# A change to a kernel

A Trainium2 kernel in raw Bass. Each change is traced through the code before it is run; then its result is given, and at the end why.

## The inputs

From the reference program:

~~~python
D_MODEL = 1024
BATCH = 1
SEQ = 512
DEPTH = 1
HEAD_DIM = 64
A_HEADS = 8
A_KV_HEADS = 2
IDX_HEADS = 8
IDX_DIM = 64
TOPK_MAX = 256
B_HEADS = 8
B_KV_HEADS = 2
WINDOW = 128
Q_BLOCK = 128
D_FF = 4 * D_MODEL
ROPE_THETA = 10000.0
RMS_EPS = 1e-6
LN_EPS = 1e-6
A_Q = A_HEADS * HEAD_DIM
A_KV = A_KV_HEADS * HEAD_DIM
IDX_Q = IDX_HEADS * IDX_DIM
B_Q = B_HEADS * HEAD_DIM
B_KV = B_KV_HEADS * HEAD_DIM
SPLIT_SIZES = (A_Q, A_KV, A_KV, IDX_Q, IDX_DIM, IDX_HEADS, B_Q, B_KV, B_KV, D_MODEL, D_MODEL)
D_IN = sum(SPLIT_SIZES)
GLA_HEADS = 4
GLA_DK = 64
GLA_DV = 128
GLA_KEY_W = GLA_HEADS * GLA_DK
GLA_VAL_W = GLA_HEADS * GLA_DV
GLA_GATE_RANK = 16
GLA_GATE_NORMALIZER = 16.0
GLA_CHUNK = 64
POOL_GROUPS = 4
POOL_WINDOWS = (2, 4, 8, 16)
POOL_W = D_MODEL // 2
POOL_GW = POOL_W // POOL_GROUPS
IN_WIDTHS = (GLA_KEY_W, GLA_KEY_W, GLA_VAL_W, GLA_VAL_W, GLA_GATE_RANK, POOL_W, D_MODEL, D_MODEL)
D_IN_2 = sum(IN_WIDTHS)
N_GROUPS = 4
EXPERTS_PER_GROUP = 8
TOP_K_IN_GROUP = 2
def setup_inputs(seed=0):
    out = dict(first_inputs(seed))
    for name, value in second_inputs(seed + 1).items():
        if name != "x":
            out[name + "_2"] = value
    return out
def setup_inputs(seed=0):
    import zlib
    import numpy as np
    out = dict(_drawn_inputs(seed))
    spreads = {}
    factors = {'idx_k_norm_b': 3.016,
     'sinks': 6.735,
     'b_router_group_2': 2.918,
     'b_router_expert_2': 4.677}
    for name, (base, spread) in spreads.items():
        noise = np.random.default_rng([zlib.crc32(name.encode()), seed]).standard_normal(out[name].shape)
        drawn = base * np.exp(spread * noise) if base else spread * noise
        out[name] = __import__('jax').numpy.asarray(drawn.astype(out[name].dtype))
    for name, factor in factors.items():
        out[name] = (out[name] * factor).astype(out[name].dtype)
    return out
~~~

## The kernel

This version passes the check below. Parts that the changes do not touch are left out, as marked.

~~~python
from contextlib import ExitStack
import concourse.bass as bass
from concourse import mybir
F32 = mybir.dt.float32
F32R = mybir.dt.float32r
I32 = mybir.dt.int32
ALU = mybir.AluOpType
ACT = mybir.ActivationFunctionType
AX = mybir.AxisListType.X
P = 128
L = 512
D = 1024
NT, NK = L // P, D // P
HD, HEADS, REP = 64, 8, 4
TOPK = 128
FF = 4 * D
QUARTERS = FF // D
DV, GH, CHUNK = 128, 4, 64
NCH = L // CHUNK
WINDOWS = (2, 4, 8, 16)
NG, EPG, NE, DE = 4, 8, 32, 256
ROWS = 64
# ... lines 23 to 31 stand in the diff
    return q if q < EXTRA_AT else PAIRS if q == EXTRA_AT else q - 1
def places_of(q):
    return (2 * q, 2 * q + 1) if q < EXTRA_AT else (2 * q,) if q == EXTRA_AT else (2 * q - 1, 2 * q)
def unit_of(n):
    return n // 2 if n <= 2 * EXTRA_AT else (n + 1) // 2
# ... lines 37 to 42 left out
ATT_SCALE = HD ** -0.5
W_SCALE = HEADS ** -0.5 * HD ** -0.5
CONST_COLS = {}
_at = 0
for _name, _n in (("ident", P), ("before", P), ("causal", P), ("earlier", P), ("pair_causal", P),
                  ("cos", L), ("sin", L), ("cos_tok", NT * 32), ("sin_tok", NT * 32),
                  ("inv_count", 4 * 16), ("iota", P), ("down4", NG), ("down8", EPG), ("row_id", 2 * NT)):
    CONST_COLS[_name] = (_at, _at + _n)
    _at += _n
CONST_WIDTH = _at
RING = 4
# ... lines 54 to 57 left out
N_CHUNKS = C_OUT2 + NK
# ... lines 59 to 123 left out
def gated_blocks(nc, A, out):
    sems, stack = {}, ExitStack()
    def S(name):
        if name not in sems:
            sems[name] = stack.enter_context(nc.semaphore(name))
        return sems[name]
    with stack:
        base = nc.sbuf_base() if callable(nc.sbuf_base) else nc.sbuf_base
        base = -(-base // 64) * 64
        def place(name, shape, offset, dt=F32):
            return nc.alloc_sbuf_tensor_at(name, shape, dt, offset=offset)
        def words(shape):
            n = 4
            for s in shape[1:]:
                n *= s
            return -(-n // 32) * 32
        def lay(at, *tensors):
            made = []
            for name, shape, *dt in tensors:
                made.append(place(name, shape, at, *dt))
                at += words(shape)
            return (*made, at)
# ... lines 146 to 164 left out
        route_at = top - sum(words(x) for x in ([P, 2, HD], *[[P, 2 * NT, HEADS]] * 4, [P, NK, L]))
        wr, brt, route_end = lay(route_at, ("wr", [P, NK, NG + NE]), ("brt", [P, NG + NE]))
        assert route_end <= top - words([P, NK, L])
        raw, whi, wlo, a_at = lay(top, ("raw", [P, RING, D]), ("whi", [P, RING, D], F32R),
                                  ("wlo", [P, RING, D], F32R))
        actA_hi, actA_lo, b_at = lay(a_at, ("actA_hi", [P, NK, L], F32R), ("actA_lo", [P, NK, L], F32R))
        actB_hi, actB_lo, s_at = lay(b_at, ("actB_hi", [P, NK, L], F32R), ("actB_lo", [P, NK, L], F32R))
        pbuf, pT, o_n, _ = lay(a_at, ("pbuf", [P, 3, L]), ("pT", [P, 2, L]), ("o_n", [P, 2, L]))
        x_tok, _ = lay(b_at, ("x_tok", [P, NT, D]))
        iqT, score, rel, ik_s, ikn, ikrope, ikt, ikT, _ = lay(
            b_at, ("iqT", [P, 4, L]), ("score", [P, NT - 1, L]), ("rel", [P, 4, L]), ("ik_s", [P, L]),
            ("ikn", [P, NT, HD]), ("ikrope", [P, NT, 2 * HD]), ("ikt", [P, 4, NT * 32]), ("ikT", [P, L]))
        sg, aqT, bqT, akT, bkT, bv_tok, end1 = lay(
            s_at, ("sg", [P, 2, NK, L]), ("aqT", [P, 4, L]), ("bqT", [P, 4, L]), ("akT", [P, 2, L]),
            ("bkT", [P, 2, L]), ("bv_tok", [P, NT, P]))
        av_tok = place("av_tok", [P, NT, P], v_tok_a_at)
        rot, rt1, vT, _ = lay(s_at, ("rot", [P, 2, L]), ("rt1", [P, L]), ("vT", [P, 2, L]))
        mixb, mixt, _ = lay(s_at + words([P, 2, NK, L]), ("mixb", [P, 2, L]), ("mixt", [P, 2, L]))
        relu_u, u_sq, ytmp, _ = lay(s_at, ("relu_u", [P, 2, L]), ("u_sq", [P, 2, L]), ("ytmp", [P, L]))
# ... lines 184 to 186 left out
        sg2, qdec, gv_tok, rsil, rsf, ssum2, go, end2 = lay(
            s_at, ("sg2", [P, 2, NK, L]), ("qdec", [P, 2, L]), ("gv_tok", [P, NT, GH * DV]),
            ("rsil", [P, GH, L]), ("rsf", [P, L]), ("ssum2", [P, L]), ("go", [P, L]))
        qs, ks, kend, pool_t, _ = lay(s_at, ("qs", [P, 2, L]), ("ks", [P, 2, L]), ("kend", [P, 2, L]),
                                      ("pool_t", [P, 2, L]))
        diff, alow, wal, pw, rs_o, dec, _ = lay(
            s_at + words([P, NK, L]), ("diff", [P, 4, L]), ("alow", [16, L]), ("wal", [16, 2 * P]),
            ("pw", [P, 4, P]), ("rs_o", [P, L]), ("dec", [P, 2, NCH]))
        gvT = place("gvT", [P, GH, L], s_at + words([P, 18, L]) + words([P, NT, GH * DV]))
        o_s, rs_h = (ssum2, go), (rs_o, rsf)
        half = words([P, 4, L])
        zs = place("zs", [P, 2, L], a_at)
        az = place("az", [P, 2, L], a_at + half // 2)
        kend_tok = place("kend_tok", [P, NT, 2 * P], a_at)
        gst = place("gst", [P, 2, NCH, DV], a_at + half)
        cs = place("cs", [P, 2, L], a_at + 2 * half)
        kdec = place("kdec", [P, 2, L], a_at + 2 * half + half // 2)
# ... lines 204 to 219 stand in the diff
        assert temps_end <= end3
        xeT, hidT, _ = lay(low_at, ("xeT", [P, 2, NK, P]), ("hidT", [P, 2, DE]))
        tabi, over_n, steps64, over_at, _ = lay(low_at + words([P, 2, NK, P]) + words([P, 2, DE]),
                                       ("tabi", [P, 2, COLS], I32), ("over_n", [1, 32], I32), ("steps64", [P, 8]),
                                       ("over_at", [P, 2], I32))
        slotv = place("slotv", [P, 2, COLS], route_at)
        gfin = place("gfin", [P, D], base + 4 * CONST_COLS["cos"][0])
# ... lines 227 to 233 stand in the diff
        bank = [stack.enter_context(nc.psum_tensor(f"bank{i}", [P, L], F32)) for i in range(RING)]
        side = [stack.enter_context(nc.psum_tensor(f"side{i}", [P, L], F32)) for i in range(4)]
        jobs = job_table()
        x_rows = nc.dram_tensor("x_rows", [L, D], F32).ap()
        y2_rows = nc.dram_tensor("y2_rows", [2 * L, D], F32).ap()
# ... lines 239 to 251 left out
        hi_made, lo_made, chunk_done, chunk_freed = S("hi_made"), S("lo_made"), S("chunk_done"), S("chunk_freed")
# ... lines 253 to 258 left out
        def for_overflow(e, over, block_of):
            with e.If(over > 1):
# ... lines 261 to 270 left out
        def _(sp):
# ... lines 272 to 274 left out
            def load_chunk(c, wait, *views):
                if wait is not None:
# ... lines 277 to 339 left out
            def load_gate_up(n, e, loaded):
                at_ = slice(e, e + 1) if isinstance(e, int) else bass.ds(e, 1)
                for h, v in enumerate((wg_v, wu_v)):
                    sp.dma_start(gu[n][:, h:h + 1, :, :].rearrange("p h j n -> p h (j n)"), v[:, at_, :])\
                      .then_inc(loaded, 16)
            def load_down(n, e, loaded):
                at_ = slice(e, e + 1) if isinstance(e, int) else bass.ds(e, 1)
                sp.dma_start(dn[n][:, :, :].rearrange("p (o j) n -> p o (j n)", o=1), wd_v[:, at_, :])\
                  .then_inc(loaded, 16)
            def gate_up(n):
                if expert_at(n) is not None:
                    load_gate_up(n % GU_BUFS, expert_at(n), S(f"gu_in{n % GU_BUFS}"))
                    return
                sp.wait_ge(S("over_ready"), 1)
                extra.append(sp.value_load(over_n[0:1, 1:2], min_val=0, max_val=NE - 1))
                load_gate_up(n % GU_BUFS, extra[0], S(f"gu_in{n % GU_BUFS}"))
            def down(n):
                load_down(n % D_BUFS, extra[0] if expert_at(n) is None else expert_at(n), S(f"down_in{n % D_BUFS}"))
# ... lines 358 to 361 left out
            for m in range(RING):
                load_out2(m)
            sp.wait_ge(chunk_freed, C_OUT2)
            gate_up(0)
# ... lines 366 to 398 stand in the diff
                sp.wait_ge(S("over_free"), i)
                e = sp.value_load(over_n[0:1, bass.ds(i + 1, 1)], min_val=0, max_val=NE - 1)
                load_gate_up(GU_OVER, e, S("over_in"))
                load_down(D_OVER, e, S("over_in"))
            for_overflow(sp, over, overflow)
            for j in range(2):
                sp.wait_ge(S(f"scattered{j}"), 16 * LAST_E // 2)
            for i in range(NT):
                sp.dma_start(y2[:, i, :, :], y2_rows.rearrange("(k t p) n -> t p k n", k=2, p=P)[i])\
                  .then_inc(S(f"y2_in{i}"), 16)
            for i in range(NT):
                sp.wait_ge(S("final_out"), i + 1)
                sp.dma_start(out[i * P:(i + 1) * P, :], y2[:, i, 1, :]).then_inc(S("stored"), 16)
            sp.wait_ge(S("stored"), 16 * NT)
        @block.gpsimd
        def _(pool):
            def second_part(slot, wait):
                pool.wait_ge(hi_made, wait)
                nc.gpsimd.tensor_tensor(wlo[:, slot, :], raw[:, slot, :], whi[:, slot, :].bitcast(F32),
                                        ALU.subtract).then_inc(lo_made, 1)
            with pool.Fori(0, N_CHUNKS // RING) as i:
                for u in range(RING):
# ... lines 421 to 427 stand in the diff
                pool.indirect_dma_start(xe[:, n, :], None, x_rows, bass.IndirectOffsetOnAxis(ap=rows, axis=0),
                                        bounds_check=row_bound, oob_is_err=False).then_inc(done, 16)
            def scatter(n, slots, done):
                pool.indirect_dma_start(y2_rows, bass.IndirectOffsetOnAxis(ap=slots, axis=0), ye[:, n, :], None,
                                        bounds_check=slot_bound, oob_is_err=False).then_inc(done, 16)
            for q in range(X_BUFS):
                gather(q, tabi[:, 1, column(q):column(q) + 1], S(f"gathered{q}"))
            pool.wait_ge(S("slots_ready"), 1)
            pool.wait_ge(S("y_zeroed"), 16 * 2 * NT)
            over = None
            for q in range(LAST_E):
                pool.wait_ge(S("y_made"), q + 1)
                scatter(q % 2, tabi[:, 0, column(q):column(q) + 1], S(f"scattered{q % 2}"))
                n = q + X_BUFS
                if n < UNITS_E:
                    if n == EXTRA_AT:
                        pool.wait_ge(S("over_listed"), 1)
                    gather(n % X_BUFS, tabi[:, 1, column(n):column(n) + 1], S(f"gathered{n % X_BUFS}"))
                elif over is None:
                    over = over_count(pool)
            def overflow(i):
# ... lines 449 to 452 left out
                gather((LAST_E - 1) % X_BUFS, over_at[:, 1:2], S("over_gathered"))
# ... lines 454 to 458 left out
            pool.wait_ge(S("scattered1"), 16 * LAST_E // 2)
            for_overflow(pool, over, overflow)
            for n in range(X_BUFS):
                pool.wait_ge(S(f"gathered{n}"), 16 * ((LAST_E - n) // X_BUFS + 1))
        def side_of(name):
            return side[jobs.at[name] % 4]
        def out_bank(c):
            return bank[c % RING]
        def tail_bank(i, n):
            return (side[0], side[1], side[2], side[3], bank[0], bank[1], bank[2], bank[3])[2 * i + n]
# ... lines 469 to 481 left out
        def _(act):
            chain = Chain(act, S("act_step"))
            a = nc.scalar.activation
            def first_part(c):
# ... lines 486 to 488 left out
                if c >= RING:
                    act.wait_ge(chunk_done, c - RING + 1)
                a(whi[:, c % RING, :], raw[:, c % RING, :], ACT.Copy).then_inc(hi_made, 1)
# ... lines 492 to 520 left out
            for c in range(C_IN, C_IN + 17):
                first_part(c + AHEAD)
                if c in ROPED:
                    r = ROPED.index(c)
                    act.wait_ge(chunk_done, c + 1)
                    if r >= 2:
                        act.wait_ge(S("roped"), r - 1)
                    for q in range(4):
                        other = 32 * (q ^ 1)
                        ins = a(rot[32 * q:32 * q + 32, r % 2, :], out_bank(c)[other:other + 32, :], ACT.Copy,
                                scale=-1.0 if q % 2 == 0 else 1.0)
# ... lines 532 to 535 left out
                if c == 12:
# ... lines 537 to 541 left out
                    a(ikT[:, :], side_of("ik_t")[:, :], ACT.Copy).then_inc(side_freed["act"], 1)
# ... lines 543 to 627 left out
            for j in range(2):
                act.wait_ge(S("decay_summed"), j + 1)
                a(az[:, j, :], cs[:, j, :], ACT.Exp, scale=1.0 / 16.0).then_inc(S("decays"), 1)
                a(zs[:, j, :], cs[:, j, :], ACT.Exp, scale=-1.0 / 16.0).then_inc(S("decays"), 1)
            for j in range(2):
                act.wait_ge(S("decay_left"), j + 1)
                a(cs[:, j, :], cs[:, j, :], ACT.Exp, scale=1.0 / 16.0).then_inc(S("decays"), 1)
            for h in range(GH):
                wait_job(act, ("gv_tok", h))
                a(gv_tok[:, :, h * DV:(h + 1) * DV], side_of(("gv_tok", h))[:, :].rearrange("p (t f) -> p t f", f=DV),
                  ACT.Copy).then_inc(side_freed["act"], 1)
# ... lines 639 to 646 left out
            for j in range(2):
                wait_job(act, ("kend_tok", j))
                a(kend_tok[:, :, j * P:(j + 1) * P], side_of(("kend_tok", j))[:, :].rearrange("p (t f) -> p t f", f=P),
                  ACT.Copy).then_inc(side_freed["act"], 1)
            def gate(c):
# ... lines 652 to 656 left out
            for c in range(C_IN2 + 17, C_IN2 + 21):
                gate(c)
# ... lines 659 to 661 left out
            for h in range(GH):
                wait_job(act, ("o", h))
                a(sq[:, 0, :], side_of(("o", h))[:, :], ACT.Square).then_inc(S("o_squares"), 1)
                gate(C_IN2 + 21 + h)
# ... lines 666 to 673 left out
                wait_freed(act, ("pool", g))
                split_first("branch2", actA_hi, 4 + g, diff[:, g, :], None)
            for c in range(C_IN2 + 25, C_IN2 + 33):
                gate(c)
# ... lines 678 to 686 stand in the diff
                    rows_out(m - 1)
                act.wait_ge(chunk_freed, C_OUT2 + m + 1)
                squares(m, xT[:, m, :], None, "sq4_made", "sum4_added")
            nc.scalar.preload_act_table_set("natural_log_exp_and_others")
# ... lines 691 to 723 stand in the diff
                act.wait_ge(S("over_gate_up_done"), i)
                nc.scalar.copy(over_v[:, 0:1], slotv[:, 0, bass.ds(i + PAIRS, 1)]).then_inc(S("over_scale_set"), 1)
                act.wait_ge(S("over_scale_set"), i)
                a(hid[:, 1, :].rearrange("s (j q) -> s q j", j=2), bank[1][:, 0:DE].rearrange("s (q j) -> s q j", j=2),
                  ACT.Silu, scale=over_v[:, 0:1]).then_inc(S("over_silu_made"), 1)
# ... lines 729 to 735 stand in the diff
                chain(a(xe[:, n % X_BUFS, :], y2[:, n, 0, :], ACT.Square, accum_out=gw[:, 12, n:n + 1]))
                guess(gw[:, 12, n:n + 1], 10 + n, gw[:, 13, n:n + 1], D, gw[:, 14, n:n + 1], False)
        @block.vector
        def _(dve):
# ... lines 740 to 742 left out
            def refine(src, dst=None, width=D, tmp=None, tmp2=None, freed=None, made=None):
                dst = rs[:, :] if dst is None else dst
                tmp = nt0[:, :] if tmp is None else tmp
                tmp2 = ssum[:, :] if tmp2 is None else tmp2
# ... lines 747 to 752 left out
            def second(stage, hi, lo, k, src, gain):
                dve.wait_ge(S(f"hi_{stage}"), k + 1)
                first = hi[:, k, :].bitcast(F32)
                if gain is None:
# ... lines 757 to 760 left out
            def add_squares(n, m, total=None, made="sq_made", added="sum_added"):
                total = ssum if total is None else total
# ... lines 763 to 779 left out
            chain(v.tensor_tensor(const("cos"), const("cos"), rs[:, :], ALU.mult))
            chain(v.tensor_tensor(const("sin"), const("sin"), rs[:, :], ALU.mult))
            def take(c, dst, by=None):
                dve.wait_ge(chunk_done, c + 1)
# ... lines 784 to 788 left out
                chain(v.tensor_tensor(rt1[:, :], out_bank(c)[:, :], const("cos"), ALU.mult), chunk_freed)
# ... lines 790 to 860 left out
            for s in range(STEPS):
# ... lines 862 to 864 left out
                if s % 8 == 7 and s >= 15:
# ... lines 866 to 868 left out
                    cols = slice(qt * P, (qt + 1) * P)
# ... lines 870 to 873 left out
                if s < UNITS:
# ... lines 875 to 885 left out
                    chain(v.tensor_tensor_reduce(
                        out=pbuf[:, s % 3, 0:nk * P], in0=side_of(("logits", s))[:, 0:nk * P], in1=bias,
                        scale=ATT_SCALE, scalar=-3.0e38, op0=ALU.add, op1=ALU.max,
# ... lines 889 to 909 left out
            def mix(first, stage, gates, hi, lo, gates_before):
                for m in range(NK + 1):
                    if m < NK:
                        c = first + m
                        dve.wait_ge(chunk_done, c + 1)
# ... lines 915 to 925 left out
            for m in range(NK + 1):
                if m < NK:
                    dve.wait_ge(chunk_done, C_OUT + m + 1)
# ... lines 929 to 932 left out
            for q in range(QUARTERS):
                up = C_MLP + 2 * NK * q
                for m in range(NK + 1):
                    if m < NK:
                        dve.wait_ge(chunk_done, up + m + 1)
# ... lines 938 to 945 left out
                for m in range(NK + 1):
                    c = up + NK + m
                    if m < NK:
                        dve.wait_ge(chunk_done, c + 1)
# ... lines 950 to 1030 left out
            def gate(c):
# ... lines 1032 to 1064 left out
            for m in range(NK):
                dve.wait_ge(chunk_done, C_OUT2 + m + 1)
# ... lines 1067 to 1103 left out
            picks8 = picks[:, :, :].rearrange("p k (t e) -> p (k t) e", e=NE)
            ids8 = const("row_id")
            every = lambda x, w: x.unsqueeze(2).broadcast_to([P, 2 * NT, w])
            chain(v.tensor_tensor(placed[:, :, 0, :], picks8, every(ids8, NE), ALU.mult))
# ... lines 1108 to 1114 left out
            place_of = side[3][:, 0:NT * NE]
            chain(v.tensor_tensor(prod[:, :, :], place_of.unsqueeze(1).broadcast_to([P, 2, NT * NE]), picks[:, :, :], ALU.mult))
            chain(v.tensor_reduce(pos[:, :], prod[:, :, :].rearrange("p k (t e) -> p (k t) e", e=NE), AX, ALU.add))
            rows64 = const("iota")[:, 0:ROWS]
            for k in range(2):
                eight = slice(NT * k, NT * (k + 1))
                chain(v.tensor_tensor(at_row[:, eight, :], rows64.unsqueeze(1).broadcast_to([P, NT, ROWS]),
                                      pos[:, eight].unsqueeze(2).broadcast_to([P, NT, ROWS]), ALU.is_equal), S("picks_placed"))
# ... lines 1123 to 1128 left out
            chain(v.tensor_tensor(placed[:, :, 1:3, :], picks8.unsqueeze(2).broadcast_to([P, 2 * NT, 2, NE]),
                                  vals[:, :, 1:3].unsqueeze(3).broadcast_to([P, 2 * NT, 2, NE]), ALU.mult), S("values_placed"))
            def list_rows(table, rows, cols, n, rows_made, slots_made):
# ... lines 1132 to 1135 left out
                chain(v.tensor_tensor(tabi[rows, 1, cols], slot, back, ALU.add), rows_made)
                chain(v.tensor_copy(tabi[rows, 0, cols], slot), slots_made)
                if slots_made is not None:
# ... lines 1139 to 1143 left out
                                          gw[:, 9, :].unsqueeze(2).broadcast_to([P, NT, P]), ALU.is_equal), S("hot_made"))
            ALL_ROWS, LOW_ROWS, FIRST, EXTRA = slice(0, P), slice(0, ROWS), slice(0, PAIRS), slice(PAIRS, COLS)
            dve.wait_ge(S("table_full"), 1)
            list_rows(bank[1][:, 0:PAIRS], ALL_ROWS, FIRST, PAIRS, S("rows_ready"), S("slots_ready"))
# ... lines 1148 to 1157 stand in the diff
                                    g_rows[:, js].unsqueeze(2).broadcast_to([P, 4, P]), ALU.mult).then_inc(S("xe_t_made"), 1)
            def hidden(j, scale, made):
                dve.wait_ge(S("silu_made"), made)
                h = hid[:, j, :].rearrange("s (j q) -> s q j", j=2)
                v.scalar_tensor_tensor(h, bank[j][:, DE:].rearrange("s (q j) -> s q j", j=2), scale, h, ALU.mult, ALU.mult)\
                    .then_inc(S("hid_made"), 1)
            def y_out(j, n_x, gate, down_done, scattered, scatters):
# ... lines 1165 to 1176 stand in the diff
                extra, upto, before = (prod[:, 0, NE * n:NE * (n + 1)] for n in range(1, 4))
                chain(v.tensor_scalar(cnt, side[3][:, NT * NE:NT * NE + NE], -1.0, None, ALU.add))
                chain(v.tensor_tensor(cmp_[:, :, :], cnt.unsqueeze(2).broadcast_to([P, NE, 7]),
                                      steps64[:, 0:7].unsqueeze(1).broadcast_to([P, NE, 7]), ALU.is_ge))
                chain(v.tensor_reduce(extra, cmp_[:, :, :], AX, ALU.add))
                chain(v.tensor_tensor_scan(upto, ones[:, 0:NE], extra, 0.0, ALU.mult, ALU.add))
                chain(v.tensor_tensor(before, upto, extra, ALU.subtract))
                below = at_row[0:1, :, :].rearrange("p a b -> p (a b)").rearrange("p (o e) -> p o e", e=NE)
                chain(v.tensor_tensor(below, upto[0:1, :].unsqueeze(1).broadcast_to([1, OVER, NE]),
                                      const("iota", 1)[:, 0:OVER].unsqueeze(2).broadcast_to([1, OVER, NE]), ALU.is_le))
                chain(v.tensor_reduce(prod[0:1, 1, 0:OVER], below, AX, ALU.add))
                chain(v.tensor_scalar(prod[0:1, 1, 0:OVER], prod[0:1, 1, 0:OVER], float(NE - 1), None, ALU.min))
                chain(v.tensor_copy(over_n[0:1, 1:1 + OVER], prod[0:1, 1, 0:OVER]))
                chain(v.tensor_copy(over_n[0:1, 0:1], upto[0:1, NE - 1:NE]), S("over_ready"))
# ... lines 1191 to 1194 left out
                chain(v.scalar_tensor_tensor(pos[:, :], pos_q[:, :], -float(ROWS), pos[:, :], ALU.mult, ALU.add))
                chain(v.tensor_tensor(at_row[:, :, :], rows64.unsqueeze(1).broadcast_to([P, 2 * NT, ROWS]),
                                      every(pos[:, :], ROWS), ALU.is_equal))
                mine = placed[:, :, 0, :]
                chain(v.tensor_tensor(mine, picks8, before.unsqueeze(1).broadcast_to([P, 2 * NT, NE]), ALU.mult))
# ... lines 1200 to 1206 left out
                chain(v.tensor_tensor(placed[:, :, :, 0:OVER], in_col.unsqueeze(2).broadcast_to([P, 2 * NT, 3, OVER]),
                                      vals[:, :, :].unsqueeze(3).broadcast_to([P, 2 * NT, 3, OVER]), ALU.mult), S("over_placed"))
            def list_overflow():
                dve.wait_ge(S("over_table_full"), 1)
# ... lines 1211 to 1228 stand in the diff
                v.tensor_copy(over_v[:, 1:3], slotv[:, :, bass.ds(i + PAIRS, 1)].rearrange("p n c -> p (n c)"))\
                    .then_inc(S("over_gain_set"), 1)
                dve.wait_ge(S("over_gain_set"), i)
                dve.wait_ge(S("over_xe_used"), i)
                for n in range(2):
                    js = slice(4 * n, 4 * n + 4)
                    v.tensor_tensor(xeT[:, 1, js, :], side[n][:, :].rearrange("p (j s) -> p j s", s=P),
                                    g_rows[:, js].unsqueeze(2).broadcast_to([P, 4, P]), ALU.mult)\
                        .then_inc(S("over_xe_t_made"), 1)
                dve.wait_ge(S("over_silu_made"), i)
                h = hid[:, 1, :].rearrange("s (j q) -> s q j", j=2)
                v.scalar_tensor_tensor(h, bank[1][:, DE:].rearrange("s (q j) -> s q j", j=2), over_v[:, 1:2], h,
# ... lines 1241 to 1259 stand in the diff
            dve.wait_ge(S("gain_in"), 16)
            for i in range(NT + 1):
                if i < NT:
                    for n in range(2):
                        t = y2[:, i, 0, n * L:(n + 1) * L]
                        dve.wait_ge(S("last_rows"), 2 * i + n + 1)
                        chain(v.tensor_tensor(t, t, tail_bank(i, n)[:, :], ALU.add), S("final_sum") if n else None)
                if i >= 1:
                    one_ = slice(i - 1, i)
                    refine(gw[:, 12, one_], gw[:, 13, one_], D, gw[:, 14, one_], gw[:, 15, one_])
                    chain(v.scalar_tensor_tensor(y2[:, i - 1, 1, :], y2[:, i - 1, 0, :], gw[:, 13, one_], gfin[:, :],
                                                 ALU.mult, ALU.mult), S("final_out"))
        @block.tensor
        def _(pe):
            mm = nc.tensor.matmul
            def open_job(name):
# ... lines 1276 to 1278 left out
                return side[i % 4]
            def close_job(ins):
                ins.then_inc(side_full, 1)
            def chunk(slot, done, hi, lo, ready, counts, two, free, between=None):
                pe.wait_ge(lo_made, done)
                if free is not None:
                    pe.wait_ge(chunk_freed, free)
                for k in range(NK):
                    if between is not None:
                        between(k)
                    pe.wait_ge(ready, counts[k])
                    b = side[slot] if two and k >= 4 else bank[slot]
# ... lines 1291 to 1295 left out
                ins.then_inc(chunk_done, 1)
# ... lines 1297 to 1305 left out
            def turn(dst, src):
                return nc.tensor.transpose(dst, src, ident[0:src.shape[0], 0:src.shape[0]])
# ... lines 1308 to 1425 left out
            for h in range(GH):
                b = open_job(("scores", h))
                rows = slice(HD * (h % 2), HD * (h % 2 + 1))
                for t in range(NT):
                    cols = slice(t * P, (t + 1) * P)
# ... lines 1431 to 1437 left out
            for h in range(GH):
                b = open_job(("o", h))
                rows = slice(HD * (h % 2), HD * (h % 2 + 1))
                for t in range(NT):
                    cols = slice(t * P, (t + 1) * P)
# ... lines 1443 to 1454 left out
            def turn_x(m):
                pe.wait_ge(chunk_freed, C_OUT2 + m + 1)
                if m >= 2:
                    pe.wait_ge(S("x_rows_made"), m - 1)
# ... lines 1459 to 1466 left out
            def beside(m):
                def between(k):
# ... lines 1469 to 1471 left out
                    if k == 6 and m == NK - 1:
                        pe.wait_ge(chunk_freed, C_OUT2)
                        pe.wait_ge(S("sum4_added"), NK - 1)
                        for i in range(NT):
                            mm(bank[3][:, i:i + 1], ssum[:, i * P:(i + 1) * P], ones[:, 0:1], start=i == 0, stop=False,
# ... lines 1477 to 1484 left out
            for i in range(NT):
                ins = mm(bank[3][:, i:i + 1], sq[:, (NK - 1) % 2, i * P:(i + 1) * P], ones[:, 0:1], start=False,
# ... lines 1487 to 1490 left out
            mm(side[3][:, 0:(NT + 1) * NE], earlier_r[:, :], picks_r[:, :, :].rearrange("p t e -> p (t e)"),
               start=True, stop=False, skip_group_check=True)
            for j in range(NT):
                ins = mm(side[3][:, (j + 1) * NE:(NT + 1) * NE].rearrange("p (t e) -> p t e", e=NE), ones_r[:, :],
                         picks_r[:, j:j + 1, :].broadcast_to([P, NT - j, NE]), start=False, stop=j == NT - 1,
                         skip_group_check=True)
            ins.then_inc(S("places_full"), 1)
            def table_of(b, what):
                for kt in range(2 * NT):
                    if what == "ids" and kt % NT == 0:
                        pe.wait_ge(S("picks_placed"), kt // NT + 1)
                    for odd in range(2):
# ... lines 1503 to 1505 left out
                        to = b[ROWS * odd:ROWS * (odd + 1), 0:n]
                        ins = mm(to if what == "ids" else to.rearrange("p (n c) -> p n c", n=2), at_row[:, kt, :], rhs,
                                 start=kt == 0, stop=kt == 2 * NT - 1)
                return ins
            table_of(bank[1], "ids").then_inc(S("table_full"), 1)
            pe.wait_ge(S("values_placed"), 1)
            table_of(bank[2], "values").then_inc(S("values_full"), 1)
            def turn_rows(n_x, gathered, count, made):
                pe.wait_ge(gathered, count)
# ... lines 1515 to 1535 stand in the diff
            def down(j, weights, hid_t_made, y_made):
                pe.wait_ge(S("hid_t_made"), hid_t_made)
                if y_made is not None:
                    pe.wait_ge(S("y_made"), y_made)
                for k in range(2):
                    for n in range(2):
                        for h, w in enumerate(weights):
                            ins = mm(bank[2 + n][ROWS * h:ROWS * (h + 1), :],
                                     hidT[:, j, k * P + ROWS * h:k * P + ROWS * (h + 1)],
                                     w[:, k, n * L:(n + 1) * L], start=k == 0, stop=k == 1)
                ins.then_inc(S("down_done"), 1)
            def turn_rows_of(q):
                turn_rows(q % X_BUFS, S(f"gathered{q % X_BUFS}"), 16 * (q // X_BUFS + 1), 2 * q if q else None)
            def down_of(q):
# ... lines 1550 to 1580 stand in the diff
                for k in range(NK):
                    ins = mm(bank[1][0:ROWS, :].rearrange("s (g n) -> s g n", g=2), xeT[:, 1, k, 0:ROWS],
                             gu[GU_OVER][:, :, k, :], start=k == 0, stop=k == NK - 1)
                ins.then_inc(S("over_gate_up_done"), 1)
                pe.wait_ge(S("over_hid_made"), i)
                for k in range(2):
                    ins = turn(side[2][:, k * P:(k + 1) * P], hid[:, 1, k * P:(k + 1) * P])
                ins.then_inc(S("over_hid_turned"), 1)
                pe.wait_ge(S("over_hid_t_made"), i)
                for k in range(2):
                    for n in range(2):
                        ins = mm(bank[2 + n][0:ROWS, :], hidT[:, 1, k * P:k * P + ROWS],
# ... lines 1593 to 1599 stand in the diff
            for i in range(NT):
                for n in range(2):
                    mm(tail_bank(i, n)[:, :], hot[:, i, :], ye[:, LAST_E % 2, n * L:(n + 1) * L], start=True, stop=True)\
                        .then_inc(S("last_rows"), 1)
def kernel(**inputs):
# ... lines 1605 to 1612 left out
    cos, sin = _np.cos(angle), _np.sin(angle)
    count = _np.concatenate([1.0 / _np.minimum(_np.arange(16) + 1.0, w) for w in WINDOWS])
    rows = lambda a: _np.broadcast_to(a, (P, a.shape[-1]))
    parts = {
        "ident": t == u, "causal": _np.where(u <= t, 0.0, NEG), "before": _np.where(u > t, 0.0, NEG),
        "earlier": t < u, "pair_causal": (t <= u) & (t // CHUNK == u // CHUNK),
        "cos": _np.tile(cos.T, (4, 1)), "sin": _np.tile(sin.T, (4, 1)),
        "cos_tok": cos.reshape(NT, P, 32).transpose(1, 0, 2).reshape(P, -1),
# ... lines 1621 to 1625 left out
    consts = _np.concatenate([parts[n].astype(f) for n in CONST_COLS], axis=1)
# ... lines 1627 to 1632 left out
    out = nc.dram_tensor("out", (L, D), _mybir.dt.float32, kind="ExternalOutput").ap()
    gated_blocks(nc, args, out)
    r = _run(nc, [arrays], core_ids=[0])
    return r.results[0]["out"].reshape(1, L, D)
~~~

## The check

Each version is built for the chip and then run in the instruction-level simulator with its race detector on. The run must end, and the outputs must be finite and agree with the reference within bounds. A version can fail by a data race, a semaphore race, a deadlock, NaN or inf, wrong values, a read of memory that it has not written, or a refusal by the build. The simulator fills memory that was never written with NaN and refuses most reads of bytes that still belong to an earlier tile.

## Change 1, to the kernel above

~~~diff
--- before.py
+++ after.py
@@ -23,9 +23,9 @@
 PAIRS = NE // 2
 OVER = 16
 COLS = PAIRS + OVER
-GU_BUFS, D_BUFS, X_BUFS = 7, 6, 4
+GU_BUFS, D_BUFS, X_BUFS = 6, 8, 4
 EXTRA_AT = 8
-GU_OVER, D_OVER = 1, 0
+GU_OVER, D_OVER = 0, 6
 UNITS_E = PAIRS + 1
 LAST_E = UNITS_E - 1
 def column(q):
@@ -204,16 +204,16 @@
         scT = place("scT", [P, GH, L], a_at + 3 * half)
         low_at = base + sum(words(x) for x in ([P, CONST_WIDTH], [P, 72], [P, P], [P, 1]))
         half_buf = words([P, NK, DE])
-        gu_at = (a_at, a_at + 2 * half_buf, top, top + 2 * half_buf, top + 4 * half_buf,
-                 top - words([P, NK, L]), b_at)
-        dn_at = (*(s_at + n * half_buf for n in range(4)), b_at + 2 * half_buf, b_at + 3 * half_buf)
+        gu_at = (a_at, a_at + 2 * half_buf, top, top + 2 * half_buf, top + 4 * half_buf, top - words([P, NK, L]))
+        dn_at = (*(s_at + n * half_buf for n in range(7)), b_at + 3 * half_buf)
         gu = [place(f"gu{n}", [P, 2, NK, DE], gu_at[n]) for n in range(GU_BUFS)]
         dn = [place(f"dn{n}", [P, 2, D], dn_at[n]) for n in range(D_BUFS)]
-        xe, ye, hid, end3 = lay(s_at + 4 * half_buf, ("xe", [P, X_BUFS, D]), ("ye", [P, 2, D]), ("hid", [P, 2, DE]))
+        xe, ye, _ = lay(b_at, ("xe", [P, X_BUFS, D]), ("ye", [P, 2, D]))
+        hid, end3 = lay(s_at + 7 * half_buf, ("hid", [P, 2, DE]))
         picks, at_row, placed, prod, cmp_, temps_end = lay(
-            s_at + 4 * half_buf + words([P, X_BUFS, D]), ("picks", [P, 2, NT * NE]), ("at_row", [P, 2 * NT, ROWS]),
+            b_at + words([P, X_BUFS, D]), ("picks", [P, 2, NT * NE]), ("at_row", [P, 2 * NT, ROWS]),
             ("placed", [P, 2 * NT, 3, NE]), ("prod", [P, 2, NT * NE]), ("cmp", [P, NE, 7]))
-        assert temps_end <= end3 - words([P, 2, DE])
+        assert temps_end <= b_at + 3 * half_buf
         ones_r, earlier_r, picks_r, temps_end = lay(
             end3 - words([P, 2, DE]), ("ones_r", [P, P], F32R), ("earlier_r", [P, P], F32R),
             ("picks_r", [P, NT + 1, NE], F32R))
@@ -227,7 +227,8 @@
         lg, gw, vals, pos, pos_q, over_v, _ = lay(
             base + 4 * CONST_COLS["cos_tok"][0], ("lg", [P, NT, NG + NE]), ("gw", [P, 16, NT]),
             ("vals", [P, 2 * NT, 3]), ("pos", [P, 2 * NT]), ("pos_q", [P, 2 * NT]), ("over_v", [P, 4]))
-        y2 = place("y2", [P, NT, 2, D], a_at)
+        y2 = place("y2", [P, NT, 2, D], top + 2 * half_buf)
+        x_out = place("x_out", [P, 2, NT, P], base + 4 * CONST_COLS["cos"][0])
         zeros = place("zeros", [P, D], s_at + 2 * half_buf)
         hot = place("hot", [P, NT, P], base + 4 * CONST_COLS["before"][0])
         assert max(end1, end2, end3) <= nc.sbuf_usable_end
@@ -366,33 +367,32 @@
             load_out2(RING)
             gate_up(1)
             load_out2(RING + 1)
-            down(0)
-            down(1)
+            for n in range(3):
+                down(n)
             load_out2(RING + 2)
-            down(2)
-            down(3)
+            sp.wait_ge(S("ready_out2"), NK)
+            for n in range(3, 5):
+                down(n)
             load_out2(RING + 3)
+            for n in range(5, 7):
+                down(n)
+            sp.wait_ge(chunk_done, N_CHUNKS)
+            for n in range(2, 5):
+                gate_up(n)
+            sp.wait_ge(S("gathered0"), 16)
+            for n in range(2):
+                sp.wait_ge(S(f"x_stored{n}"), 16 * NK // 2)
+            gate_up(5)
+            down(7)
             sp.dma_start(gfin[:, :], A["norm_f_g_2"].partition_broadcast(P)).then_inc(S("gain_in"), 16)
-            sp.wait_ge(chunk_done, N_CHUNKS)
-            gate_up(2)
-            gate_up(3)
-            sp.wait_ge(S("x_stored"), 16 * NT)
-            gate_up(4)
-            sp.wait_ge(S("gathered0"), 16)
-            gate_up(5)
-            gate_up(6)
-            down(4)
-            down(5)
-            n_gu, n_down = GU_BUFS, D_BUFS
-            for q in range(UNITS_E):
-                while n_gu <= NE and unit_of(n_gu - GU_BUFS) == q:
-                    sp.wait_ge(S("gate_up_done"), q + 1)
-                    gate_up(n_gu)
-                    n_gu += 1
-                while n_down <= NE and unit_of(n_down - D_BUFS) == q - 1:
-                    sp.wait_ge(S("down_done"), q)
-                    down(n_down)
-                    n_down += 1
+            for q in range(GU_BUFS // 2, UNITS_E):
+                for n in places_of(q):
+                    sp.wait_ge(S("gate_up_done"), unit_of(n - GU_BUFS) + 1)
+                    gate_up(n)
+                for n in places_of(q):
+                    if n >= D_BUFS:
+                        sp.wait_ge(S("down_done"), unit_of(n - D_BUFS) + 1)
+                        down(n)
             over = over_count(sp)
             def overflow(i):
                 sp.wait_ge(S("down_done"), LAST_E)
@@ -421,7 +421,8 @@
                     second_part(u, RING * i + (u + 1))
             for c in range(N_CHUNKS // RING * RING, N_CHUNKS):
                 second_part(c % RING, c + 1)
-            pool.wait_ge(S("x_stored"), 16 * NT)
+            for n in range(2):
+                pool.wait_ge(S(f"x_stored{n}"), 16 * NK // 2)
             pool.wait_ge(S("rows_ready"), 1)
             row_bound, slot_bound = pool.to_reg(L - 1), pool.to_reg(2 * L - 1)
             def gather(n, rows, done):
@@ -678,9 +679,13 @@
             mix_parts(C_BR2, "out2", actB_hi)
             def rows_out(m):
                 act.wait_ge(S("x_turned"), m + 1)
-                a(xe[:, :, :].rearrange("q i (j p) -> q i p j", j=NK)[:, :, 16 * m:16 * m + 16, :],
-                  side[1 + m % 2][:, :].rearrange("q (i p j) -> q i p j", i=NT, j=NK), ACT.Copy, scale=0.5)\
+                if m >= 2:
+                    act.wait_ge(S(f"x_stored{m % 2}"), 16 * (m // 2))
+                a(x_out[:, m % 2, :, :].rearrange("p i f -> p (i f)"), side[1 + m % 2][:, :], ACT.Copy, scale=0.5)\
                     .then_inc(S("x_rows_made"), 1)
+                act.wait_ge(S("x_rows_made"), m + 1)
+                act.dma_start(x_rows.rearrange("(i p) f -> p i f", p=P)[:, :, m * P:(m + 1) * P], x_out[:, m % 2, :, :])\
+                    .then_inc(S(f"x_stored{m % 2}"), 16)
             for m in range(NK):
                 first_part(C_OUT2 + m + AHEAD)
                 if m:
@@ -691,33 +696,24 @@
             act.wait_ge(S("sums_full"), 1)
             guess(bank[3][:, 0:NT], 9, gw[:, 13, :], D, gw[:, 14, :], False)
             rows_out(NK - 1)
-            act.wait_ge(S("x_rows_made"), NK)
-            for i in range(NT):
-                act.dma_start(x_rows[i * P:(i + 1) * P, :], xe[:, i, :]).then_inc(S("x_stored"), 16)
             act.wait_ge(S("group_shifted"), 1)
             a(prod[:, 1, 0:NT * NG], prod[:, 1, 0:NT * NG], ACT.Exp).then_inc(S("group_exp"), 1)
             act.wait_ge(S("expert_shifted"), 1)
             a(gw[:, 6, :], gw[:, 6, :], ACT.Exp).then_inc(S("expert_exp"), 1)
             nc.scalar.preload_act_table_set("silu_and_others")
-            def silu(p, j, gate_done, hid_free):
-                act.wait_ge(S("gate_up_done"), gate_done)
-                if hid_free is not None:
-                    act.wait_ge(S("hid_turned"), hid_free)
+            act.wait_ge(S("values_listed"), 1)
+            over = None
+            def silu_and_turned(q):
+                j, p = q % 2, column(q)
+                act.wait_ge(S("gate_up_done"), q + 1)
                 a(hid[:, j, :].rearrange("s (j q) -> s q j", j=2), bank[j][:, 0:DE].rearrange("s (q j) -> s q j", j=2),
                   ACT.Silu, scale=slotv[:, 0, p:p + 1]).then_inc(S("silu_made"), 1)
-            def hidden_out(j, turned, down_before):
-                act.wait_ge(S("hid_turned"), turned)
-                if down_before is not None:
-                    act.wait_ge(S("down_done"), down_before)
+                act.wait_ge(S("hid_turned"), q + 1)
                 a(hidT[:, j, :], side[2][:, 0:DE], ACT.Copy).then_inc(S("hid_t_made"), 1)
-            act.wait_ge(S("values_listed"), 1)
-            over = None
-            for q in range(UNITS_E):
+            for q in range(LAST_E):
                 if q == EXTRA_AT:
                     act.wait_ge(S("over_listed"), 1)
-                if q:
-                    hidden_out((q - 1) % 2, q, q - 2 if q >= 3 else None)
-                silu(column(q), q % 2, q + 1, q - 1 if q >= 2 else None)
+                silu_and_turned(q)
                 if q == EXTRA_AT:
                     over = over_count(act)
             def overflow(i):
@@ -729,7 +725,7 @@
                 act.wait_ge(S("over_hid_turned"), i)
                 a(hidT[:, 1, :], side[2][:, 0:DE], ACT.Copy).then_inc(S("over_hid_t_made"), 1)
             for_overflow(act, over, overflow)
-            hidden_out(LAST_E % 2, UNITS_E, LAST_E - 1)
+            silu_and_turned(LAST_E)
             nc.scalar.preload_act_table_set("natural_log_exp_and_others")
             for n in range(NT):
                 act.wait_ge(S("final_sum"), n + 1)
@@ -1148,10 +1144,8 @@
             chain(v.memset(slotv[:, :, :], 0.0))
             dve.wait_ge(S("values_full"), 1)
             chain(v.tensor_copy(slotv[:, :, FIRST], bank[2][:, 0:2 * PAIRS].rearrange("p (n c) -> p n c", n=2)), S("values_listed"))
-            def rows_turned(j, used, gate_up_before):
+            def rows_turned(j, used):
                 dve.wait_ge(S("xe_used"), used)
-                if gate_up_before is not None:
-                    dve.wait_ge(S("gate_up_done"), gate_up_before)
                 for n in range(2):
                     js = slice(4 * n, 4 * n + 4)
                     v.tensor_tensor(xeT[:, j, js, :], side[n][:, :].rearrange("p (j s) -> p j s", s=P),
@@ -1165,12 +1159,9 @@
                 dve.wait_ge(S("down_done"), down_done)
                 if scattered is not None:
                     dve.wait_ge(scattered, scatters)
-                x = xe[:, n_x, :].rearrange("s (j p) -> s p j", j=NK)
                 for n in range(2):
-                    half_ = slice(n * L // NK, (n + 1) * L // NK)
-                    ins = v.scalar_tensor_tensor(ye[:, j, n * L:(n + 1) * L].rearrange("s (p j) -> s p j", j=NK),
-                                                 bank[2 + n][:, :].rearrange("s (p j) -> s p j", j=NK), gate,
-                                                 x[:, half_, :], ALU.mult, ALU.add)
+                    cols = slice(n * L, (n + 1) * L)
+                    ins = v.scalar_tensor_tensor(ye[:, j, cols], bank[2 + n][:, :], gate, xe[:, n_x, cols], ALU.mult, ALU.add)
                 ins.then_inc(S("y_made"), 1)
             def place_overflow():
                 cnt = prod[:, 0, 0:NE]
@@ -1211,18 +1202,18 @@
                 table = side[3][LOW_ROWS, 192:192 + 3 * OVER]
                 list_rows(table[:, 0:OVER], LOW_ROWS, EXTRA, OVER, None, None)
                 chain(v.tensor_copy(slotv[LOW_ROWS, :, EXTRA], table[:, OVER:].rearrange("p (n c) -> p n c", n=2)), S("over_listed"))
-            rows_turned(0, 1, None)
+            def y_of(q):
+                y_out(q % 2, q % X_BUFS, slotv[:, 1, column(q):column(q) + 1], q + 1,
+                      S(f"scattered{q % 2}") if q >= 2 else None, 16 * (q // 2))
+            rows_turned(0, 1)
             place_overflow()
             over = None
-            for q in range(UNITS_E):
-                if q < LAST_E:
-                    rows_turned((q + 1) % 2, q + 2, q if q else None)
+            for q in range(LAST_E):
                 hidden(q % 2, slotv[:, 0, column(q):column(q) + 1], q + 1)
+                rows_turned((q + 1) % 2, q + 2)
                 if q == 0:
                     list_overflow()
-                if q:
-                    y_out((q - 1) % 2, (q - 1) % X_BUFS, slotv[:, 1, column(q - 1):column(q - 1) + 1], q,
-                          S(f"scattered{(q - 1) % 2}") if q >= 3 else None, 16 * ((q - 1) // 2))
+                y_of(q)
                 if q == EXTRA_AT:
                     over = over_count(dve)
             def overflow(i):
@@ -1241,19 +1232,17 @@
                                        ALU.mult, ALU.mult).then_inc(S("over_hid_made"), 1)
                 dve.wait_ge(S("over_down_done"), i)
                 dve.wait_ge(S("over_free"), i)
-                x = xe[:, (LAST_E - 1) % X_BUFS, :].rearrange("s (j p) -> s p j", j=NK)
                 for n in range(2):
-                    ins = v.scalar_tensor_tensor(ye[:, 1, n * L:(n + 1) * L].rearrange("s (p j) -> s p j", j=NK),
-                                                 bank[2 + n][:, :].rearrange("s (p j) -> s p j", j=NK), over_v[:, 2:3],
-                                                 x[:, n * L // NK:(n + 1) * L // NK, :], ALU.mult, ALU.add)
+                    cols = slice(n * L, (n + 1) * L)
+                    ins = v.scalar_tensor_tensor(ye[:, 1, cols], bank[2 + n][:, :], over_v[:, 2:3],
+                                                 xe[:, (LAST_E - 1) % X_BUFS, cols], ALU.mult, ALU.add)
                 ins.then_inc(S("over_y_made"), 1)
                 dve.wait_ge(S("over_scattered"), i * 16)
                 v.memset(over_v[:, 3:4], 0.0).then_inc(S("over_free"), 1)
-            dve.wait_ge(S("scattered1"), 16 * LAST_E // 2)
             v.memset(over_v[:, 3:4], 0.0).then_inc(S("over_free"), 1)
             for_overflow(dve, over, overflow)
-            y_out(LAST_E % 2, LAST_E % X_BUFS, slotv[:, 1, column(LAST_E):column(LAST_E) + 1], UNITS_E,
-                  S("scattered0"), 16 * LAST_E // 2)
+            hidden(LAST_E % 2, slotv[:, 0, column(LAST_E):column(LAST_E) + 1], UNITS_E)
+            y_of(LAST_E)
             for i in range(NT):
                 dve.wait_ge(S(f"y2_in{i}"), 16)
                 chain(v.tensor_tensor(y2[:, i, 0, :], y2[:, i, 0, :], y2[:, i, 1, :], ALU.add))
@@ -1515,21 +1504,17 @@
                 if made is not None:
                     pe.wait_ge(S("xe_t_made"), made)
                 for k in range(NK):
-                    ins = turn(side[k // 4][:, (k % 4) * P:(k % 4 + 1) * P], xe[:, n_x, k * P:(k + 1) * P])
+                    ins = turn(side[k // 4][:, (k % 4) * P:(k % 4 + 1) * P], xe[:, n_x, :].rearrange("s (p j) -> s j p", j=NK)[:, k, :])
                 ins.then_inc(S("xe_used"), 1)
-            def gate_up(j, weights, rows_made, hid_made):
+            def gate_up(j, weights, rows_made):
                 pe.wait_ge(S("xe_t_made"), rows_made)
-                if hid_made is not None:
-                    pe.wait_ge(S("hid_made"), hid_made)
                 for k in range(NK):
                     for h, w in enumerate(weights):
                         ins = mm(bank[j][ROWS * h:ROWS * (h + 1), :].rearrange("s (g n) -> s g n", g=2),
                                  xeT[:, j, k, ROWS * h:ROWS * (h + 1)], w[:, :, k, :], start=k == 0, stop=k == NK - 1)
                 ins.then_inc(S("gate_up_done"), 1)
-            def turn_hidden(j, hid_made, hid_t_made):
+            def turn_hidden(j, hid_made):
                 pe.wait_ge(S("hid_made"), hid_made)
-                if hid_t_made is not None:
-                    pe.wait_ge(S("hid_t_made"), hid_t_made)
                 for k in range(2):
                     ins = turn(side[2][:, k * P:(k + 1) * P], hid[:, j, k * P:(k + 1) * P])
                 ins.then_inc(S("hid_turned"), 1)
@@ -1550,31 +1535,31 @@
                 for n in places_of(q):
                     pe.wait_ge(S(f"down_in{n % D_BUFS}"), 16 * (n // D_BUFS + 1))
                 down(q % 2, [dn[n % D_BUFS] for n in places_of(q)], q + 1, q if q else None)
+            def gate_up_of(q):
+                for n in places_of(q):
+                    pe.wait_ge(S(f"gu_in{n % GU_BUFS}"), 32 * (n // GU_BUFS + 1))
+                gate_up(q % 2, [gu[n % GU_BUFS] for n in places_of(q)], 2 * q + 2)
             over = None
             turn_rows_of(0)
-            for q in range(UNITS_E):
-                for n in places_of(q):
-                    pe.wait_ge(S(f"gu_in{n % GU_BUFS}"), 32 * (n // GU_BUFS + 1))
-                gate_up(q % 2, [gu[n % GU_BUFS] for n in places_of(q)], 2 * q + 2, q - 1 if q >= 2 else None)
-                if q:
-                    turn_hidden((q - 1) % 2, q, q - 1 if q >= 2 else None)
-                if q < LAST_E:
-                    turn_rows_of(q + 1)
+            for q in range(LAST_E):
+                gate_up_of(q)
+                turn_rows_of(q + 1)
                 if q == 0:
                     pe.wait_ge(S("over_placed"), 1)
                     for kt in range(2 * NT):
                         ins = mm(side[3][0:ROWS, 192:192 + 3 * OVER].rearrange("p (n o) -> p n o", o=OVER),
                                  at_row[:, kt, :], placed[:, kt, :, 0:OVER], start=kt == 0, stop=kt == 2 * NT - 1)
                     ins.then_inc(S("over_table_full"), 1)
-                else:
-                    down_of(q - 1)
+                turn_hidden(q % 2, q + 1)
+                down_of(q)
                 if q == EXTRA_AT:
                     over = over_count(pe)
             def overflow(i):
                 pe.wait_ge(S("xe_t_made"), 2 * UNITS_E)
                 pe.wait_ge(S("over_gathered"), i * 16)
+                over_x = xe[:, (LAST_E - 1) % X_BUFS, :].rearrange("s (p j) -> s j p", j=NK)
                 for k in range(NK):
-                    ins = turn(side[k // 4][:, (k % 4) * P:(k % 4 + 1) * P], xe[:, (LAST_E - 1) % X_BUFS, k * P:(k + 1) * P])
+                    ins = turn(side[k // 4][:, (k % 4) * P:(k % 4 + 1) * P], over_x[:, k, :])
                 ins.then_inc(S("over_xe_used"), 1)
                 pe.wait_ge(S("over_in"), i * 48)
                 pe.wait_ge(S("over_xe_t_made"), i * 2)
@@ -1593,7 +1578,8 @@
                                  dn[D_OVER][:, k, n * L:(n + 1) * L], start=k == 0, stop=k == 1)
                 ins.then_inc(S("over_down_done"), 1)
             for_overflow(pe, over, overflow)
-            turn_hidden(LAST_E % 2, UNITS_E, LAST_E)
+            gate_up_of(LAST_E)
+            turn_hidden(LAST_E % 2, UNITS_E)
             down_of(LAST_E)
             pe.wait_ge(S("hot_made"), 1)
             pe.wait_ge(S("y_made"), UNITS_E)
~~~

### Trace

**Step 1, inventory in diff order.**
- Constants: `GU_BUFS` 7→6, `D_BUFS` 6→8, `GU_OVER` 1→0, `D_OVER` 0→6.
- Layout: `gu_at`, `dn_at`; `xe`, `ye` and temporaries move to `b_at`; `hid` stays where it was, now written `s_at + 7 * half_buf`; `y2` moves to `top + 2 * half_buf`; new `x_out` on the `cos` columns.
- `sp`: load order, new waits on `ready_out2`, `x_stored0/1`; new refill loop.
- Pool: waits on two `x_stored{n}`.
- ACT: `rows_out` stores each slice; `silu_and_turned` fused, two waits dropped; unit 16 runs after the overflow.
- DVE: `rows_turned`, `y_out` in natural column order, loop reordered, `scattered1` wait dropped.
- PE: strided row transposes, loop reordered.

**Step 2, space.** `half_buf` is 8192 bytes. `xe` takes `b_at`..+16384, `ye` to +24576, `dn7` to +32768, which is `s_at`. `dn0`..`dn6` end at `s_at`+57344, and `hid` (2048) ends at +59392. The old `end3` was 32768+16384+8192+2048 = 59392, so it is unchanged. Temporaries: 1024+2048+3072+1024+896 = 8064, within `ye`'s 8192, so `assert temps_end <= b_at + 3 * half_buf` holds.

**Step 3, early loads into old data.** `gu0`, `gu1` cover actA as before. Does `down(2)`, now earlier, hit live `sg2`? `dn2` is `sg2[:,1,0:4]`, needed for mix trips 0 to 3. `sp.wait_ge(chunk_freed, C_OUT2)` requires trip 7's freeing operation, later in DVE order. `zeros` shares those bytes; its writers are left out, and the printed part of `sp` never had a `y_zeroed` wait here. `dn4` covers `mixb`/`mixt` (32768..40960). The added `ready_out2 >= NK` precedes it; its increments are left out, although the stage name "out2" matches `mix_parts`. `dn5`, `dn6` cover `gv_tok`, `rsil`, `rsf`, `ssum2`, whose printed use belongs to the GLA stage before this.

**Step 4, actB reuse.** `xe` lies on `actB_hi`, the temporaries on `actB_lo`. `picks` and its companions appear after DVE's loop `dve.wait_ge(chunk_done, C_OUT2 + m + 1)` for all m, so the matmuls are finished. Gathers wait for `rows_ready`, still later. `down(7)` follows `chunk_done, N_CHUNKS`. If a gather skips out-of-range rows, `xe` holds finite, fully written actB bytes rather than NaN.

**Step 5, `x_out`.** It is 2·4·128·4 = 4096 bytes, exactly cos plus sin, as is `gfin`. For m=0, 1 no wait; m=2 waits `x_stored0 >= 16`; m=7 waits `x_stored1 >= 48`. Each semaphore ends at 64, equal to `16 * NK // 2`. `act.wait_ge(S("x_rows_made"), m + 1)` makes the DMA wait for its own copy. One DMA at most is in flight per semaphore, satisfying the Trainium skill's DMA page, which asks for one semaphore per in-flight slot. `gfin` is loaded after both waits, and pool gathers too.

**Step 6, column order.** The old copy read `side` as `(i p j)` in natural feature order and permuted into `xe`. The new copy is natural. The transpose reads `"s (p j) -> s j p"` at k, features 8p+k, matching weights loaded as `p (j n)`. `y_out` adds natural `xe` to natural `bank`; overflow does likewise. The 128-element operand stepping 8 fp32 still takes its partitions from dim 0.

**Step 7, refill loop.** q=3: n=6,7 wait `gate_up_done` 1. q=4: n=8,9 wait 2, then `down_done` 1. q=8: n=16 waits 6, and fills `extra` before `down(16)`, which waits 5. q=16: n=31,32 wait 14, then 13. Slots are gu1, gu2, dn7, dn0; previous users 25, 26, 23, 24 lie in units 13, 13, 12, 12. Counts agree with PE's `32 * (n // GU_BUFS + 1)`. `gate_up(5)`, over the area below `top`, waits for `gathered0`, after the table and routing.

**Step 8, PE/ACT/DVE cycle at q=0.** PE runs gate_up(0), turn_rows(1) after `xe_t_made` 2, the overflow table after `over_placed`, then waits `hid_made` 1. DVE's rows_turned(0), place_overflow and hidden(0) supply these; ACT's silu needs only `gate_up_done` 1. DVE then takes `xe_used` 2, `over_table_full` and `down_done` 1. No ring closes.

**Step 9, dropped waits.** Middle trip q=6.
- `xeT[1]` for unit 7: gate_up(5) precedes gate_up(6), whose completion gave `silu_made`.
- `hidT[0]`: could down(4) still be reading? DVE's y_of(4) waited for its `down_done` before hidden(6), and `hid_made`→`hid_turned` carries that to ACT.
- `hid[0]`: ACT itself waited for unit 4's `hid_turned`.
- `bank[0]`: PE waited `hid_made` in turn_hidden(4).
- `side[2]`: down(5) waited `hid_t_made` 6.
- `bank[2]`, `bank[3]`: down(6) waits `y_made` 6.
- `ye[0]`: waits `scattered0 >= 48`, three earlier even scatters. The first `ye` write, y_of(0), follows list_overflow, hence PE's reads of `at_row` and `placed`.

**Step 10, overflow and tail.** Does DVE write `ye[:,1]` before scatter 15 lands, its wait gone? Its rows come from PE's `over_gathered`, issued after pool's `scattered1 >= 128`; ordered. `gu0` and `dn6` last served n=30, unit 15, covered by `down_done, LAST_E`. Unit 16 needs `xeT[0]` and `xe[0]`, untouched by overflow, which uses parity 1 and `xe[3]`. Its down pass follows `hid_made` 17, after DVE's overflow reads of `bank[2]`, `bank[3]`. `gathered0` reaches 80, `xe_t_made` 34.

**Step 11, `y2`.** It spans gu3 and gu4. Their last loads are n=27, 28 in unit 14; unit 16 uses gu1, gu2. `scattered0 >= 128` includes unit 14's scatter, so those reads have ended.

**Step 12, weighing.** No printed line yields a fault. Left out are the `ready_out2` increments and the mix interior. The riskiest new access is `y2` landing beside unit 16's weights, closed by `sp.wait_ge(S(f"scattered{j}"), 16 * LAST_E // 2)` and the slot numbers. A pass is forecast; the residual risk is an unseen use of the early `dn` bytes.

Verdict before the run: it passes the check (chance of passing: 80 in 100).

### Result

The version passed the check. It also gave the right result on a Trainium2 chip.

## Why change 1 passed

A near version failed with a data race:

~~~text
RaceCondition: Single-core race (core 0)
WRITE(dn4_141) without proper synchronization with prior op READ(mixb_101) which is DVE instruction #899, but this WRITE is only synchronized with DVE instructions through #897. The current op is SDMA packets on HWDGE queue of SP (qSPDynamicHW) engines 0,1,2,3,4,5,6,7,8,9,10,11,12,13,14,15 (#220 on engine 0).
Prior Instruction I-5153 : DVE TensorTensor wait:S[hi_out2]>=7 out=[dt.float32r@actB_lo_78_set+3072:[[4096, 128], [1, 512]]] in=[dt.float32@mixb_101_set:[[1024, 128], [1, 512]], dt.float32@actB_hi_77_set+3072:[[4096, 128], [1, 512]]] op=AluOpType.subtract  update:S[ready_out2]++1
[cut]
~~~

From that version to this one:

~~~diff
--- before.py
+++ after.py
@@ -371,4 +371,5 @@
                 down(n)
             load_out2(RING + 2)
+            sp.wait_ge(S("ready_out2"), NK)
             for n in range(3, 5):
                 down(n)
@@ -380,5 +381,6 @@
                 gate_up(n)
             sp.wait_ge(S("gathered0"), 16)
-            sp.wait_ge(S("x_stored"), 16 * NK)
+            for n in range(2):
+                sp.wait_ge(S(f"x_stored{n}"), 16 * NK // 2)
             gate_up(5)
             down(7)
@@ -420,5 +422,6 @@
             for c in range(N_CHUNKS // RING * RING, N_CHUNKS):
                 second_part(c % RING, c + 1)
-            pool.wait_ge(S("x_stored"), 16 * NK)
+            for n in range(2):
+                pool.wait_ge(S(f"x_stored{n}"), 16 * NK // 2)
             pool.wait_ge(S("rows_ready"), 1)
             row_bound, slot_bound = pool.to_reg(L - 1), pool.to_reg(2 * L - 1)
@@ -678,10 +681,10 @@
                 act.wait_ge(S("x_turned"), m + 1)
                 if m >= 2:
-                    act.wait_ge(S("x_stored"), 16 * (m - 1))
+                    act.wait_ge(S(f"x_stored{m % 2}"), 16 * (m // 2))
                 a(x_out[:, m % 2, :, :].rearrange("p i f -> p (i f)"), side[1 + m % 2][:, :], ACT.Copy, scale=0.5)\
                     .then_inc(S("x_rows_made"), 1)
                 act.wait_ge(S("x_rows_made"), m + 1)
                 act.dma_start(x_rows.rearrange("(i p) f -> p i f", p=P)[:, :, m * P:(m + 1) * P], x_out[:, m % 2, :, :])\
-                    .then_inc(S("x_stored"), 16)
+                    .then_inc(S(f"x_stored{m % 2}"), 16)
             for m in range(NK):
                 first_part(C_OUT2 + m + AHEAD)
~~~

The weakest place is the load of `dn4`. It starts at `s_at + 4 * half_buf` = `s_at` + 32768, and `words([P, 2, NK, L])` is also 32768, so its 8192 bytes are exactly `mixb` and `mixt`. DVE still reads these late in the out2 mix.

The near version issued `down(3)` and `down(4)` straight after `load_out2(RING + 2)`. Its message names the pair: the write of `dn4_141` against DVE #899, a subtract reading `mixb_101`, while the load was ordered only through #897. That subtract waits `hi_out2` >= 7 and writes `actB_lo` at offset 3072 = 6·512, so it is k = 6. It increments `ready_out2`.

The earlier `sp.wait_ge(chunk_freed, C_OUT2)` therefore does not cover it. Most likely this is because the mix makes the second part of a chunk one trip after freeing it; that body is left out.

The passing version adds `sp.wait_ge(S("ready_out2"), NK)` before `for n in range(3, 5)`. With one increment per second part, the count 8 means all eight subtracts have completed. The same diff also splits `x_stored` into one semaphore per parity, because in the near version two stores could be in flight on the one semaphore; the message does not report that, so this run shows nothing about it.

The rule comes from the message: an overwriting DMA must be ordered after the last read of those bytes, not after an earlier instruction of the reading engine. The simulator passed, and the chip gave the right result.

The trace in hindsight. Step 3 decided it: it put `dn4` at 32768..40960 on `mixb`/`mixt` and found the `ready_out2` wait before the load. That step rested on left-out lines, taking the increments from the stage name "out2". The message confirms one increment, on the k = 6 subtract. The recount of sizes, slots, refill counts and semaphore totals agrees with the printed code. Step 12 named `y2` as the riskiest access; the near run shows `dn4` was the place that broke. The pass settles its residual doubt about the early `dn` bytes, and the use of `mixb` and `mixt` inside the unprinted mix.

To carry over. When a weight load is moved earlier onto bytes of a pipelined stage's scratch, find the last instruction that reads that scratch and wait on the semaphore that instruction increments. A count that frees the stage's PSUM banks may be met before that read.
